# A change to a kernel

A Trainium2 kernel in raw Bass for eight cores. Each change is traced through the code before it is run; then its result is given, and at the end why.

## The inputs

From the reference program:

~~~python
D_MODEL = 1024
BATCH = 8
SEQ = 4096
DEPTH = 1
N_META = 16
SWA_HEADS = 8
SWA_KV_HEADS = 2
SWA_HEAD_DIM = 64
SWA_WIDTH = SWA_HEADS * SWA_HEAD_DIM
SWA_KV_WIDTH = SWA_KV_HEADS * SWA_HEAD_DIM
WINDOW = 128
GLA_HEADS = 4
GLA_WIDTH = D_MODEL - SWA_WIDTH
GLA_V_DIM = GLA_WIDTH // GLA_HEADS
GLA_K_DIM = GLA_V_DIM // 2
GLA_K_WIDTH = GLA_HEADS * GLA_K_DIM
GLA_GATE_RANK = 16
GLA_TAU = 16.0
GLA_CHUNK = 64
D_FF = ((8 * D_MODEL + 3 * 256 - 1) // (3 * 256)) * 256
LN_EPS = 1e-5
RMS_EPS = 1e-6
ALPHA = (2.0 * DEPTH) ** 0.25
BETA = (8.0 * DEPTH) ** -0.25
IN_SPLITS = (SWA_WIDTH, SWA_KV_WIDTH, SWA_KV_WIDTH,
             GLA_K_WIDTH, GLA_K_WIDTH, GLA_WIDTH,
             GLA_WIDTH, GLA_GATE_RANK)
D_IN = int(sum(IN_SPLITS))
NEG_INF = -1e30
def setup_inputs(seed: int = 0) -> dict:
    key = jax.random.key(seed)
    ks = jax.random.split(key, 20)
    f32 = jnp.float32
    nrm = lambda k, shape, s: jax.random.normal(k, shape, dtype=f32) * s
    col_scale = np.ones((D_IN,), dtype=np.float32)
    off = np.concatenate([[0], np.cumsum(IN_SPLITS)])
    col_scale[off[2]:off[3]] = BETA
    col_scale[off[5]:off[6]] = BETA
    return {
        "x": nrm(ks[0], (BATCH, SEQ, D_MODEL), 1.0),
        "meta_tokens": nrm(ks[1], (N_META, D_MODEL), 1.0),
        "ln_in_g": 1.0 + nrm(ks[2], (D_MODEL,), 0.02),
        "ln_in_b": nrm(ks[3], (D_MODEL,), 0.02),
        "w_in": nrm(ks[4], (DEPTH, D_MODEL, D_IN), D_MODEL ** -0.5) * jnp.asarray(col_scale),
        "b_in": nrm(ks[5], (DEPTH, D_IN), 0.02),
        "w_gate_lr2": nrm(ks[6], (DEPTH, GLA_GATE_RANK, GLA_K_WIDTH), GLA_GATE_RANK ** -0.5),
        "b_gate_lr2": nrm(ks[7], (DEPTH, GLA_K_WIDTH), 0.1),
        "attn_sinks": nrm(ks[8], (DEPTH, SWA_HEADS), 0.5),
        "gla_norm_g": 1.0 + nrm(ks[9], (DEPTH, GLA_V_DIM), 0.02),
        "w_out": nrm(ks[10], (DEPTH, D_MODEL, D_MODEL), BETA * D_MODEL ** -0.5),
        "ln1_g": 1.0 + nrm(ks[11], (DEPTH, D_MODEL), 0.02),
        "ln1_b": nrm(ks[12], (DEPTH, D_MODEL), 0.02),
        "w_ffn_gate": nrm(ks[13], (DEPTH, D_MODEL, D_FF), D_MODEL ** -0.5),
        "w_ffn_up": nrm(ks[14], (DEPTH, D_MODEL, D_FF), D_MODEL ** -0.5),
        "w_ffn_down": nrm(ks[15], (DEPTH, D_FF, D_MODEL), BETA * D_FF ** -0.5),
        "ln2_g": 1.0 + nrm(ks[16], (DEPTH, D_MODEL), 0.02),
        "ln2_b": nrm(ks[17], (DEPTH, D_MODEL), 0.02),
    }
~~~

## The kernel

This version passes the check below. Parts that the changes do not touch are left out, as marked.

~~~python
import numpy as np
from contextlib import ExitStack
import ml_dtypes
import concourse.bass as bass
import concourse.mybir as mybir
from concourse.bass_utils import run_bass_kernel_spmd
F32 = mybir.dt.float32
BF16 = mybir.dt.bfloat16
AF = mybir.ActivationFunctionType
ALU = mybir.AluOpType
D = 1024
NM = 16
DFF = 2816
NFC = DFF // 128
ALPHA = 2.0 ** 0.25
LN_EPS = 1e-5
RMS_EPS = 1e-6
TB = 512
LN8 = float(np.log(0.125))
NS = 5
NWI, NWD = 9, 11
C_TRI, C_Q, C_K, C_QG, C_KG, C_GLR, C_GN, C_SINK, C_NH, C_EPS = 0, 128, 136, 138, 140, 142, 143, 144, 152, 156
NC32 = 160
B_ID, B_CUR, B_PREV, B_ONE, B_ONEM = 0, 128, 256, 384, 448
NC16 = 512
V_GLA, V_SWA, V_R = 0, 512, 640
def host_consts():
# ... lines 28 to 42 left out
    for h in range(8):
        qrows[0, h, :] = slopes[h]
        qrows[1, h, :] = -slopes[h] * np.tile(a, TB // 128)
# ... lines 46 to 48 left out
    kb[0, :, :] = np.tile(a, 5)[None, :]
# ... lines 50 to 57 left out
    return c
def front_steps(b):
    s = [(("k", b, 0), 3.5), (("vs", b, 0), 2.0), (("gl", b, 0), 1.8)]
    s += [(("q", b, h), 1.8) for h in range(4)]
    s += [(("lg", b, 0), 1.0), (("lg", b, 1), 1.0), (("sp", b, 0), 0.0)]
    s += [(("q", b, 4), 1.8), (("q", b, 5), 1.8)]
    s += [(("cu", b, 0), 1.0), (("cu", b, 1), 1.0)]
    s += [(("q", b, 6), 1.8), (("q", b, 7), 1.8)]
    s += [(("qg", b, 0), 1.8), (("qg", b, 1), 1.8), (("kg", b, 0), 1.8), (("kg", b, 1), 1.8)]
    s += [(("vg", b, 0), 3.6), (("vg", b, 1), 3.6), (("rg", b, 0), 3.6), (("rg", b, 1), 3.6)]
    return s
def tile_steps(b, j):
    half = ("half", 0, 0)
    s = [("sc", b, 2 * j), half, ("kt", b, j), ("am", b, j), half]
    s += [("ot", b, j - 1)] if j > 0 else []
    s += [half, ("pv", b, 2 * j), half]
    s += [("op", b, j - 1), ("n1", b, j - 1)] if j > 0 else []
    s += [("sc", b, 2 * j + 1), half]
    s += [("m1", b, j - 1)] if j > 0 else []
    s += [("o", b, j), half, half, ("pv", b, 2 * j + 1), ("og", b, j), half]
    return s
def end_steps(b, nblk, dn):
    nxt = b + 1 < nblk
    d = [[dn[n]] if dn else [] for n in range(22)]
    n0 = lambda kind, j: [(kind, b + 1, j)] if nxt else []
    s = [("c1", b, 0), ("c1", b, 1)] + d[0] + [("ot", b, 3)] + d[1] + d[2] + [("op", b, 3), ("n1", b, 3)]
    s += d[3] + [("t1", b, 0)] + d[4] + [("m1", b, 3), ("c1", b, 2)] + d[5] + [("t1", b, 1)] + n0("ln", 0) + d[6] + d[7]
    s += [("c1", b, 3), ("t1", b, 2)] + n0("m0", 0) + d[8] + d[9] + n0("c0", 0) + [("t1", b, 3)] + d[10] + n0("ln", 1)
    s += d[11] + n0("t0", 0) + d[12] + n0("m0", 1) + d[13] + n0("c0", 1) + n0("ln", 2) + d[14] + n0("t0", 1)
    s += d[15] + n0("m0", 2) + n0("ln", 3) + d[16] + n0("c0", 2) + d[17] + n0("m0", 3) + d[18] + n0("t0", 2)
    s += d[19] + n0("c0", 3) + d[20] + d[21] + n0("t0", 3)
    return s
def first_order(nblk):
    casts = [("cf", 0, i) for i in range(NFC + NWD)]
    order = [("set", 0, 0), ("ml", 0, 0), ("lo", 0, 0), ("ln", 0, 0), ("m0", 0, 0), ("ln", 0, 1), ("m0", 0, 1), ("c0", 0, 0),
             ("t0", 0, 0), ("ln", 0, 2), ("m0", 0, 2), ("c0", 0, 1), ("t0", 0, 1), ("ln", 0, 3), ("m0", 0, 3), ("c0", 0, 2),
             ("t0", 0, 2), ("c0", 0, 3), ("t0", 0, 3)]
    steps = [step for step, _ in front_steps(0)]
    steps += [("xl", 1, j) for j in range(4)] if nblk > 1 else []
    for j in range(4):
        steps += [step for step in tile_steps(0, j) if step[0] != "half"]
    steps += end_steps(0, nblk, None)
    for n, step in enumerate(steps):
        order.append(step)
        if n >= 20 and n % 5 == 0:
            order += casts[:1]
            casts = casts[1:]
    return order, casts
def spread(order, casts):
    out, n, need = [], 0, {("gu", i): ("cf", 0, i) for i in range(NFC)}
    need.update({("wd", i): ("cf", 0, NFC + i) for i in range(NWD)})
    for step in order:
        kind, b, i = step
        if kind in ("gg", "gp", "dn"):
            c = need[CHUNK[kind](i)]
            while c in casts:
                out.append(casts.pop(0))
        out.append(step)
        n += 1 if n or kind == "gg" else 0
        if casts and n and n % 2 == 0:
            out.append(casts.pop(0))
    return out
def step_order(nblk):
    order, casts = first_order(nblk)
    for b in range(nblk):
        if b == 1:
            order = spread(order, casts)
        halves = [(kind, b, f) for f in range(NFC) for kind in ("gg", "gp")]
        dn = [("dn", b, i) for i in range(22)]
        norms = [(kind, b - 1, j) for j in range(4) for kind in ("n2", "m2")] if b > 0 else []
        if b + 1 == nblk:
            for n, step in enumerate(halves + dn):
                order += [step] + (norms[:1] if n % 3 == 2 else [])
                norms = norms[1:] if n % 3 == 2 else norms
            continue
        order += [halves.pop(0), halves.pop(0)]
        front = front_steps(b + 1)
        total, at, early = sum(w for _, w in front), 0.0, 10
        for n, (step, w) in enumerate(front):
            order.append(step)
            at += w
            order += norms[:1]
            norms = norms[1:]
            while early > max(0.0, 10 - 10 * at / total):
                order.append(halves.pop(0))
                early -= 1
        order += [("xl", b + 2, j) for j in range(4)] if b + 2 < nblk else []
        for j in range(4):
            for step in tile_steps(b + 1, j):
                order.append(halves.pop(0) if step[0] == "half" else step)
        order += halves + end_steps(b + 1, nblk, dn)
    order += [(kind, nblk - 1, j) for j in range(4) for kind in ("n2", "m2")]
    return order if nblk > 1 else spread(order, casts)
CHUNK = {"k": lambda i: ("wi", 0), "vs": lambda i: ("wi", 0), "q": lambda i: ("wi", 1 + i // 4), "qg": lambda i: ("wi", 3),
         "kg": lambda i: ("wi", 4), "vg": lambda i: ("wi", 5 + i), "rg": lambda i: ("wi", 7 + i), "gg": lambda i: ("gu", i),
         "gp": lambda i: ("gu", i),
         "dn": lambda i: ("wd", i // 2)}
NBANK = {"lo": 1, "k": 2, "vs": 1, "gl": 1, "lg": 1, "cu": 1, "q": 1, "qg": 1, "kg": 1, "vg": 2, "rg": 2, "kt": 1, "am": 1,
         "o": 2, "ot": 1, "op": 2, "t0": 1, "t1": 1, "sc": 3, "pv": 1}
NBANK_META = {"k": 1, "vs": 1, "gl": 1, "lg": 1, "cu": 1, "kg": 2, "vg": 1, "rg": 1}
def weight_plan(order):
    number, chunks, last = {}, [], []
    for step in order:
        kind, b, i = step
        if kind in CHUNK:
# ... lines 163 to 170 left out
    return number, chunks, last
def bank_plan(order):
    banks, n = {}, 0
    for step in order:
        kind, b, i = step
        k = NBANK.get(kind, 0)
        if kind in NBANK_META and b == 0 and (kind not in ("lg", "cu", "kg") or i == 1) and (kind != "rg" or i == 0):
            k += NBANK_META[kind]
        banks[step] = [(n + m) % 4 for m in range(k)]
        n += k
    return banks
def numbered(order, kinds):
    return {step: n for n, step in enumerate(s for s in order if s[0] in kinds)}
class Waits:
    def __init__(self, engine):
        self.engine, self.met = engine, {}
    def wait_ge(self, s, v):
        if v > self.met.get(s.name, 0):
            self.engine.wait_ge(s, v)
            self.met[s.name] = v
def build(nblk):
    S = nblk * TB
    nc = bass.Bass("TRN2", target_bir_lowering=False, dynamic_dma_scratch_size=4096)
    di = lambda n, s, d=F32: nc.dram_tensor(n, s, d, kind="ExternalInput").ap()
# ... lines 195 to 197 left out
    w_in = di("w_in", [NWI, 128, 2048])
    w_glr = di("w_glr", [128, 128])
# ... lines 200 to 209 left out
    out = nc.dram_tensor("out", [S, D], F32, kind="ExternalOutput").ap()
    wi_s = nc.dram_tensor("wi_s", [NWI, 128, 2048], BF16).ap()
    gu_s = nc.dram_tensor("gu_s", [NFC, 128, 2048], BF16).ap()
    wd_s = nc.dram_tensor("wd_s", [NWD, 128, 2048], BF16).ap()
    order = step_order(nblk)
# ... lines 215 to 218 left out
    for step, n in numbered(order, ("t0", "t1")).items():
        assert htn[("c" + step[0][1],) + step[1:]] == n
    wslot = lambda step: wnum[(step[1],) + CHUNK[step[0]](step[2])]
    tok = lambda b, j: 4 * (b % 3) + j
    with ExitStack() as es:
        sb = lambda n, s, d: es.enter_context(nc.sbuf_tensor(n, s, d))
        WS = [sb(f"WS{i}", [128, 2048], BF16) for i in range(NS)]
        W_OUT = sb("W_OUT", [128, 8, D], BF16)
        WGL = sb("WGL", [128, 8, 16], BF16)
        LNC = sb("LNC", [128, 6, D], F32)
        BTOK = sb("BTOK", [128, 1152], F32)
# ... lines 230 to 232 left out
        TOK = [sb(f"TOK{i}", [128, D], F32) for i in range(12)]
        HB = [sb(f"HB{i}", [128, D], BF16) for i in range(2)]
        HT0 = sb("HT0", [128, 8, TB], BF16)
        HMT = sb("HMT", [128, 8, 16], BF16)
        HT1 = sb("HT1", [128, 8, TB], BF16)
        QST = sb("QST", [67, 8, TB], BF16)
        KST = sb("KST", [67, 2, 640], BF16)
        VS = sb("VS", [128, 5, 128], BF16)
        KMT = sb("KMT", [67, 2, 32, 16], BF16)
        VM = sb("VM", [33, 2, 64], BF16)
        PT = sb("PT", [128, 2, TB], BF16)
        PTM = sb("PTM", [33, 2, TB], BF16)
        RDEN = sb("RDEN", [128, 256], F32)
        AT = sb("AT", [128, NFC, TB], BF16)
        SGF = sb("SGF", [128, TB], F32)
        GLR = sb("GLR", [32, TB], F32)
        GLRM = sb("GLRM", [32, 16], F32)
        GE = sb("GE", [128, 4, 256], F32)
        G32 = sb("G32", [128, 4, TB], F32)
        EBL = sb("EBL", [128, 2, 2, 4], F32)
        QTZ = sb("QTZ", [128, 4, TB], BF16)
        KTT = sb("KTT", [128, 2, TB], BF16)
        VG = sb("VG", [128, 4, TB], BF16)
        KH = sb("KH", [128, 2, 128], BF16)
        AM = sb("AM", [128, 4, 128], BF16)
        U = sb("U", [128, 2, 128], F32)
        SBF = sb("SBF", [128, 2, 128], BF16)
        OGB = sb("OGB", [128, TB], BF16)
        OST = sb("OST", [128, 4, TB], BF16)
        OGT = sb("OGT", [128, 4, TB], BF16)
        SQJ = sb("SQJ", [128, TB], BF16)
        SS = sb("SS", [128, 2, 4], F32)
        LNS = [sb(f"LNS{i}", [128, 16], F32) for i in range(4)]
        PB = [es.enter_context(nc.psum_tensor(f"PB{i}", [128, 512], F32)) for i in range(8)]
        PH = [p[:].bitcast(BF16) for p in PB]
        EB1 = G32[:, 0:2, :]
        EB2 = G32[:, 2:4, :]
        TH = [GE[:, 2 * i:2 * i + 2, :] for i in range(2)]
        WX = [AT[:, 4 * i:4 * i + 4, :].rearrange("p a b -> p (a b)") for i in range(4)]
        WOF = TOK[8:12]
        HM = HT1[:].rearrange("p a b -> p (a b)").bitcast(F32)
        XM = HM[0:16, 0:1024]
        GEM = HM[0:16, 1024:1280]
        EB2M = HM[:, 1280:1312].rearrange("p (k t) -> p k t", k=2)
        KTM = HM[:, 1312:1328].bitcast(BF16).rearrange("p (k t) -> p k t", k=2)
        KHM = HM[0:16, 1328:1456].bitcast(BF16)
        VGM = HM[0:16, 1456:1712].bitcast(BF16)
        IDB = C16[:, B_ID:B_ID + 128]
        TRI = C32[:, C_TRI:C_TRI + 128]
        MCUR = C16[:, B_CUR:B_CUR + 128]
        MPREV = C16[:, B_PREV:B_PREV + 128]
        bias = lambda c, rows=slice(0, 128): C32[rows, c:c + 1]
        sem = lambda n: es.enter_context(nc.semaphore(n))
        m_ln0, m_lnc, m_c16, m_c32, m_wg2, m_aug, m_btok, m_wgl, m_wout, m_wof = (
            sem(n) for n in ("m_ln0", "m_lnc", "m_c16", "m_c32", "m_wg2", "m_aug", "m_btok", "m_wgl", "m_wout", "m_wof"))
        m_x = [sem(f"m_x{i}") for i in range(12)]
        m_out = [sem(f"m_out{i}") for i in range(12)]
        m_ws = [sem(f"m_ws{i}") for i in range(NS)]
        m_cast = [sem(f"m_cast{i}") for i in range(6)]
        m_wc = [sem(f"m_wc{i}") for i in range(NWI)]
        m_wb = [sem(f"m_wb{i}") for i in range(NWI)]
        m_meta = sem("m_meta")
        (p_meta, p_ht, p_k, p_vs, p_gl, p_lg, p_cu, p_q, p_qg, p_kg, p_vg, p_rg, p_kt, p_a, p_o, p_u, p_ot, p_op,
         p_sc, p_pv, p_gu, p_dn) = (sem(n) for n in (
            "p_meta", "p_ht", "p_k", "p_vs", "p_gl", "p_lg", "p_cu", "p_q", "p_qg", "p_kg", "p_vg", "p_rg", "p_kt", "p_a",
            "p_o", "p_u", "p_ot", "p_op", "p_sc", "p_pv", "p_gu", "p_dn"))
        (a_set, a_meta, a_hb, a_ht, a_kp, a_k, a_glr, a_ge, a_sp, a_cu, a_q, a_tg, a_kh, a_sq, a_ot, a_pt, a_ptm, a_sg) = (
            sem(n) for n in ("a_set", "a_meta", "a_hb", "a_ht", "a_kp", "a_k", "a_glr", "a_ge", "a_sp", "a_cu", "a_q", "a_tg", "a_kh",
                             "a_sq", "a_ot", "a_pt", "a_ptm", "a_sg"))
        (d_set, d_meta, d_ls, d_lv, d_lt, d_lo, d_vp, d_vs, d_qg, d_kg, d_vg, d_r, d_rg, d_am, d_u, d_sbf, d_og, d_rd, d_ost,
         d_h1, d_sg, d_at, d_hr) = (sem(n) for n in (
            "d_set", "d_meta", "d_ls", "d_lv", "d_lt", "d_lo", "d_vp", "d_vs", "d_qg", "d_kg", "d_vg", "d_r", "d_rg", "d_am", "d_u",
            "d_sbf", "d_og", "d_rd", "d_ost", "d_h1", "d_sg", "d_at", "d_hr"))
        g_set, g_rs, g_se, g_ss, g_pt = (sem(n) for n in ("g_set", "g_rs", "g_se", "g_ss", "g_pt"))
        NDSET = 5
        ncast = lambda name, i: {"gu": 0, "wd": NFC}[name] + i
        block = es.enter_context(nc.Block())
        @block.sync
        def _(sp):
            on = Waits(sp)
            def load_weights(n):
                b, name, i = wchunks[n]
                if n >= NS:
                    kind, lb, li = wlast[n - NS]
                    if n < 2 * NS:
                        on.wait_ge(m_wb[n - NS], 16)
                    if kind in ("vs", "kg") and lb == 0:
                        on.wait_ge(p_meta, {"vs": 3, "kg": 8}[kind])
                    elif kind == "vs":
                        on.wait_ge(p_vs, lb + 1)
# ... lines 323 to 344 left out
            for step in order:
# ... lines 346 to 359 left out
                elif kind == "xl":
# ... lines 361 to 365 left out
                    t = 4 * b + i
                    sp.dma_start(out=TOK[s][:], in_=x[t * 128:(t + 1) * 128, :]).then_inc(m_x[s], 16)
                elif kind in CHUNK and b == 0 and CHUNK[kind](i) == ("wi", kept):
                    c = kept
                    on.wait_ge(m_wc[c], 16)
                    sp.dma_start(out=wi_s[c], in_=WS[c][:] if c < NS else WX[c - NS]).then_inc(m_wb[c], 16)
                    kept += 1
                    if kept == 8:
# ... lines 374 to 380 left out
            for s in range(12):
                on.wait_ge(m_out[s], 16 * ((nblk - 1 - s // 4) // 3 + 1))
        @block.gpsimd
        def _(pool):
            on = Waits(pool)
            def cast(c, o, a):
                if c >= 6:
                    on.wait_ge(m_cast[c % 6], 16 * (c // 6))
                pool.dma_start(out=o, in_=a).then_inc(m_cast[c % 6], 16)
            for step in order:
                kind, b, i = step
                T = 4 * b + i
                if kind == "set":
                    on.wait_ge(m_x[1], 16)
                    for c in range(NS):
                        pool.dma_start(out=WS[c][:], in_=w_in[c]).then_inc(m_wc[c], 16)
                        if c == 0:
                            pool.dma_start(out=WGL[:].rearrange("p k n -> p (k n)"), in_=w_glr).then_inc(m_wgl, 16)
                    for c in range(NS, NWI):
                        pool.dma_start(out=WX[c - NS], in_=w_in[c]).then_inc(m_wc[c], 16)
                    pool.dma_start(out=W_OUT[:, 0:4, :].rearrange("p k n -> p (k n)"), in_=w_out[0]).then_inc(m_wout, 16)
                elif kind == "cf":
                    if i < NFC:
                        cast(i, gu_s[i], w_gu[i])
                    else:
                        cast(i, wd_s[i - NFC], w_fd[i - NFC])
                elif kind in ("ml", "ln", "n1", "n2"):
                    n = lnn[step]
                    L = LNS[n % 4][0:16] if kind == "ml" else LNS[n % 4]
                    on.wait_ge(m_c32, 16)
                    on.wait_ge(d_lv, n + 1)
                    pool.tensor_tensor(out=L[:, 14:15], in0=L[:, 14:15], in1=C32[0:L.shape[0], C_NH:C_NH + 1],
                                       op=ALU.pow).then_inc(g_rs, 1)
                elif kind == "m2":
                    s = tok(b, i)
                    on.wait_ge(d_lo, lnn[("n2", b, i)] + 1)
                    pool.dma_start(out=out[T * 128:(T + 1) * 128, :], in_=TOK[s][:]).then_inc(m_out[s], 16)
                elif kind == "sc":
                    n = 8 * b + i
                    n0 = 2 * n - min(n, 2)
                    nt = 1 if n < 2 else 2
                    for t, m in ((0, MCUR), (1, MPREV))[:nt]:
                        on.wait_ge(m_c16, 16)
                        on.wait_ge(a_pt, n0 + t + 1)
                        v = PT[:, t, :].rearrange("p (g q) -> p g q", g=4)
                        pool.tensor_tensor(out=v, in0=v, in1=m.unsqueeze(1).broadcast_to([128, 4, 128]),
                                           op=ALU.mult).then_inc(g_pt, 1)
                elif kind == "og":
                    on.wait_ge(a_sq, T + 1)
                    pool.tensor_tensor(out=SS[:, T % 2, :], in0=SS[:, T % 2, :], in1=C32[:, C_EPS:C_EPS + 4],
                                       op=ALU.add).then_inc(g_se, 1)
                    on.wait_ge(g_se, T + 1)
                    pool.tensor_tensor(out=SS[:, T % 2, :], in0=SS[:, T % 2, :], in1=C32[:, C_NH:C_NH + 4],
                                       op=ALU.pow).then_inc(g_ss, 1)
        @block.tensor
        def _(pe):
            on = Waits(pe)
            freed = {}
            def bank(k, s, v):
                if k in freed:
                    on.wait_ge(*freed[k])
                freed[k] = (s, v)
                return PB[k]
            def weights(step):
                kind, b, i = step
                if (b,) + CHUNK[kind](i) not in wnum:
                    c = CHUNK[kind](i)[1]
                    on.wait_ge(m_wc[c], 16)
                    return WX[c - NS]
                n = wslot(step)
                if n < NS:
                    on.wait_ge(m_wc[n], 16)
                    return WS[n]
                on.wait_ge(m_ws[n % NS], 16 * (n // NS))
                return WS[n % NS]
            def mm_group(o, pairs):
                n = len(pairs)
                for idx, (l, r) in enumerate(pairs):
                    ins = pe.matmul(o, lhsT=l, rhs=r, start=(idx == 0), stop=(idx == n - 1))
                return ins
            for step in order:
                kind, b, i = step
                T = 4 * b + i
# ... lines 464 to 475 left out
                elif kind in ("t0", "t1"):
# ... lines 477 to 480 left out
                    for kk in range(8):
                        ins = pe.transpose(out=PH[bk[0]][:, kk * 128:(kk + 1) * 128], in_=HB[n % 2][:, kk * 128:(kk + 1) * 128],
                                           identity=IDB)
                    ins.then_inc(p_ht, 1)
                elif kind == "k":
                    W = weights(step)
# ... lines 487 to 490 left out
                    if b == 0:
                        on.wait_ge(a_meta, 2)
                        o = bank(bk[2], a_meta, 4)
                        for k in range(2):
                            ins = mm_group(o[0:64, k * 16:(k + 1) * 16],
                                           [(W[:, kk * 256 + 64 * k:kk * 256 + 64 * k + 64], HMT[:, kk, :]) for kk in range(8)])
                        ins.then_inc(p_meta, 1)
                elif kind == "vs":
                    W = weights(step)
# ... lines 500 to 504 left out
                    if b == 0:
                        o = bank(bk[1], d_meta, 1)
                        mm_group(o[0:16, 0:128], [(HMT[:, kk, :], W[:, kk * 256 + 128:kk * 256 + 256])
                                                  for kk in range(8)]).then_inc(p_meta, 1)
                elif kind == "gl":
                    on.wait_ge(m_wgl, 16)
                    o = bank(bk[0], a_glr, b + 1)
                    mm_group(o[0:16, :], [(WGL[:, kk, :], HT0[:, kk, :]) for kk in range(8)]).then_inc(p_gl, 1)
                    if b == 0:
                        o = bank(bk[1], a_meta, 5)
                        mm_group(o[0:16, 0:16], [(WGL[:, kk, :], HMT[:, kk, :]) for kk in range(8)]).then_inc(p_meta, 1)
                elif kind == "lg":
                    on.wait_ge(m_wg2, 16)
                    on.wait_ge(a_glr, b + 1)
                    on.wait_ge(d_set, NDSET)
                    o = bank(bk[0], a_ge, 2 * b + i + 1)
                    for m in range(2):
                        ins = pe.matmul(o[:, m * 256:(m + 1) * 256], lhsT=GLR[:, (2 * i + m) * 128:(2 * i + m + 1) * 128],
                                        rhs=WG2[:, :], start=True, stop=True)
                    ins.then_inc(p_lg, 1)
                    if b == 0 and i == 1:
                        on.wait_ge(a_meta, 5)
                        o = bank(bk[1], a_meta, 6)
                        pe.matmul(o[0:16, 0:256], lhsT=GLRM[:, :], rhs=WG2[:, :], start=True, stop=True).then_inc(p_meta, 1)
                elif kind == "cu":
                    on.wait_ge(m_c32, 16)
# ... lines 531 to 536 left out
                    if b == 0 and i == 1:
                        on.wait_ge(a_meta, 7)
                        o = bank(bk[1], a_meta, 9)
                        for p in range(2):
                            ins = pe.matmul(o[:, p * 16:(p + 1) * 16], lhsT=GEM[:, p * 128:(p + 1) * 128], rhs=TRI[0:16, 0:16],
                                            start=True, stop=True)
                        ins.then_inc(p_meta, 1)
                elif kind == "q":
                    W = weights(step)
# ... lines 546 to 548 left out
                elif kind in ("qg", "kg"):
                    W = weights(step)
                    o = bank(bk[0], d_qg if kind == "qg" else d_kg, 2 * b + i + 1)
                    mm_group(o[:, :], [(W[:, kk * 256 + 128 * i:kk * 256 + 128 * i + 128], HT0[:, kk, :])
                                       for kk in range(8)]).then_inc(p_qg if kind == "qg" else p_kg, 1)
                    if kind == "kg" and b == 0 and i == 1:
                        o = bank(bk[1], d_meta, 2)
# ... lines 556 to 564 left out
                elif kind in ("vg", "rg"):
                    W = weights(step)
# ... lines 567 to 650 left out
                elif kind == "pv":
# ... lines 652 to 658 left out
                    onem = C16[0:33, B_ONEM:B_ONEM + 64]
                    on.wait_ge(g_pt, n0 + (2 if t > 0 else 1))
                    on.wait_ge(a_ptm, n + 1)
                    on.wait_ge(d_vs, b + 1)
                    on.wait_ge(d_meta, 1)
                    on.wait_ge(d_set, NDSET)
                    pb = bank(bk[0], d_ost, n + 1)
                    for hf in range(2):
# ... lines 667 to 671 left out
                    for hf in range(2):
# ... lines 673 to 676 left out
                        ins = pe.matmul(o, lhsT=onem, rhs=ptm[:, :, hf, :], start=False, stop=True)
                    ins.then_inc(p_pv, 1)
                elif kind == "gg":
                    n = b * NFC + i
                    W = weights(step)
                    on.wait_ge(a_ht, htn[("c1", b, 3)] + 1)
                    o = bank(4 + 2 * (i % 2), d_sg, n + 1)
                    mm_group(o[:, :], [(W[:, kk * 128:(kk + 1) * 128], HT1[:, kk, :]) for kk in range(8)]).then_inc(p_gu, 1)
                elif kind == "gp":
                    n = b * NFC + i
                    W = weights(step)
                    o = bank(5 + 2 * (i % 2), d_at, n + 1)
                    mm_group(o[:, :], [(W[:, 1024 + kk * 128:1024 + (kk + 1) * 128], HT1[:, kk, :]) for kk in range(8)]).then_inc(p_gu, 1)
                elif kind == "dn":
                    n, hf, s = b * 22 + i, i // 11, i % 11
                    W = weights(step)
                    on.wait_ge(d_at, b * NFC + 2 * s + 2)
                    for sub in range(2):
                        fc = 2 * s + sub
                        w0 = (i % 2) * 1024 + sub * 512
                        for j in range(4):
                            if fc == 0:
                                bank(4 + j, d_hr, 8 * b + 4 * hf + j + 1)
                            ins = pe.matmul(PB[4 + j][:, :], lhsT=AT[:, fc, j * 128:(j + 1) * 128], rhs=W[:, w0:w0 + 512],
                                            start=(fc == 0), stop=(fc == NFC - 1))
                    ins.then_inc(p_dn, 1)
        @block.scalar
        def _(act):
            on = Waits(act)
            for step in order:
                kind, b, i = step
                T = 4 * b + i
                bk = banks[step]
                if kind == "lo":
                    on.wait_ge(d_lo, lnn[("ml", 0, 0)] + 1)
                    act.activation(out=HB[1][0:16, :], in_=XM, func=AF.Copy).then_inc(a_meta, 1)
                    on.wait_ge(p_meta, 1)
                    act.activation(out=HMT[:], in_=PH[bk[0]][:, 0:128].rearrange("p (k t) -> p k t", k=8),
                                   func=AF.Copy).then_inc(a_meta, 1)
                    on.wait_ge(m_c32, 16)
                    act.mul(out=C32[0:64, C_Q:C_Q + 8], in_=C32[0:64, C_Q:C_Q + 8], mul=0.125).then_inc(a_set, 1)
                    act.activation(out=C32[32:33, C_SINK:C_SINK + 8], in_=C32[32:33, C_SINK:C_SINK + 8], func=AF.Exp).then_inc(a_set, 1)
                elif kind in ("c0", "c1"):
                    n = htn[step]
                    on.wait_ge(d_lo, lnn[("ln" if kind == "c0" else "n1", b, i)] + 1)
                    on.wait_ge(p_ht, n - 1)
                    on.wait_ge(p_meta, 1)
                    act.activation(out=HB[n % 2][:], in_=TOK[tok(b, i)][:], func=AF.Copy).then_inc(a_hb, 1)
                elif kind in ("t0", "t1"):
                    n = htn[("c" + kind[1], b, i)]
                    dst = HT0 if kind == "t0" else HT1
                    on.wait_ge(p_ht, n + 1)
                    act.activation(out=dst[:, :, i * 128:(i + 1) * 128], in_=PH[bk[0]].rearrange("p (k t) -> p k t", k=8),
                                   func=AF.Copy).then_inc(a_ht, 1)
                elif kind == "k":
# ... lines 732 to 740 left out
                    if b == 0:
                        on.wait_ge(p_meta, 2)
                        for k in range(2):
                            act.activation(out=KMT[0:64, k, :, :], in_=PB[bk[2]][0:64, k * 16:(k + 1) * 16].unsqueeze(1)
                                           .broadcast_to([64, 32, 16]), func=AF.Identity, bias=bias(C_K + k, slice(0, 64)),
                                           scale=1.0).then_inc(a_meta, 1)
                elif kind == "gl":
                    on.wait_ge(p_gl, b + 1)
                    on.wait_ge(a_glr, b)
                    on.wait_ge(d_set, NDSET)
                    act.activation(out=GLR[0:16, :], in_=PB[bk[0]][0:16, :], func=AF.Identity, bias=bias(C_GLR, slice(0, 16)),
                                   scale=1.0).then_inc(a_glr, 1)
                    if b == 0:
                        on.wait_ge(p_meta, 4)
                        act.activation(out=GLRM[0:16, :], in_=PB[bk[1]][0:16, 0:16], func=AF.Identity,
                                       bias=bias(C_GLR, slice(0, 16)), scale=1.0).then_inc(a_meta, 1)
                elif kind == "lg":
# ... lines 758 to 762 left out
                    if b == 0 and i == 1:
                        on.wait_ge(p_meta, 5)
                        act.activation(out=GEM, in_=PB[bk[1]][0:16, 0:256], func=AF.Exp, scale=-1.0).then_inc(a_meta, 1)
                elif kind == "sp":
# ... lines 767 to 771 left out
                elif kind == "cu":
# ... lines 773 to 781 left out
                    if b == 0 and i == 1:
                        on.wait_ge(p_meta, 6)
                        v = PB[bk[1]][:, 0:32].rearrange("p (k t) -> p k t", k=2)
                        act.activation(out=EB2M, in_=v, func=AF.Exp, scale=-1.0).then_inc(a_meta, 1)
# ... lines 786 to 843 left out
        def _(dve):
            on = Waits(dve)
            def norm_first(n, t, L, gain):
                P = t.shape[0]
                on.wait_ge(d_lo, n - 3)
                dve.bn_stats(out=L[:, 0:6], in_=t[:, 0:512])
                dve.bn_stats(out=L[:, 6:12], in_=t[:, 512:1024]).then_inc(d_ls, 1)
                on.wait_ge(d_ls, 2 * n + 1)
                dve.bn_aggr(out=L[:, 12:14], in_=L[:, 0:12]).then_inc(d_ls, 1)
                on.wait_ge(d_ls, 2 * n + 2)
                dve.tensor_scalar(out=L[:, 14:15], in0=L[:, 13:14], scalar1=LN_EPS, scalar2=None, op0=ALU.add).then_inc(d_lv, 1)
                dve.scalar_tensor_tensor(out=t, in0=t, scalar=L[:, 12:13], in1=LNC[0:P, gain, :], op0=ALU.subtract,
                                         op1=ALU.mult).then_inc(d_lt, 1)
            def norm_last(n, t, L, gain):
                P = t.shape[0]
                on.wait_ge(g_rs, n + 1)
                on.wait_ge(d_lt, n + 1)
                dve.scalar_tensor_tensor(out=t, in0=t, scalar=L[:, 14:15], in1=LNC[0:P, gain + 1, :], op0=ALU.mult,
                                         op1=ALU.add).then_inc(d_lo, 1)
            for step in order:
                kind, b, i = step
                T = 4 * b + i
                bk = banks[step]
                if kind == "set":
                    dve.memset(VM[:], 0.0).then_inc(d_set, 1)
                    dve.memset(GLR[:], 1.0).then_inc(d_set, 1)
                    dve.memset(GLRM[:], 1.0).then_inc(d_set, 1)
                    dve.memset(PTM[:], 0.0).then_inc(d_set, 1)
                    dve.memset(QTZ[:], 0.0)
                elif kind == "ml":
                    on.wait_ge(m_meta, 16)
                    on.wait_ge(m_ln0, 32)
                    norm_first(lnn[step], XM, LNS[lnn[step] % 4][0:16], 0)
                elif kind == "lo":
                    n = lnn[("ml", 0, 0)]
                    norm_last(n, XM, LNS[n % 4][0:16], 0)
                    on.wait_ge(d_set, 4)
                    on.wait_ge(a_set, 2)
                    on.wait_ge(m_c16, 16)
                    for h in range(8):
                        k, g = h // 4, h % 4
                        ins = dve.tensor_scalar(out=PTM[32:33, k, g * 128:(g + 1) * 128].rearrange("p (a c) -> p a c", a=2), in0=C16[32:33, B_ONE:B_ONE + 64].unsqueeze(1)
                                                .broadcast_to([1, 2, 64]), scalar1=C32[32:33, C_SINK + h:C_SINK + h + 1],
                                                scalar2=None, op0=ALU.mult)
                    ins.then_inc(d_set, 1)
                elif kind in ("ln", "n1", "n2"):
                    s = tok(b, i)
# ... lines 891 to 893 left out
                    else:
                        on.wait_ge(m_lnc, 64)
                        on.wait_ge(d_h1, 2 * T + 2)
                        if kind == "n2":
                            on.wait_ge(d_hr, 8 * b + 5 + i)
                    norm_first(lnn[step], TOK[s][:], LNS[lnn[step] % 4], {"ln": 0, "n1": 2, "n2": 4}[kind])
                elif kind in ("m0", "m1", "m2"):
                    n = lnn[({"m0": "ln", "m1": "n1", "m2": "n2"}[kind], b, i)]
                    norm_last(n, TOK[tok(b, i)][:], LNS[n % 4], {"m0": 0, "m1": 2, "m2": 4}[kind])
                elif kind == "vs":
# ... lines 904 to 909 left out
                    dve.tensor_tensor(out=VS[:, 1:5, :], in0=PB[bk[0]][:, :].rearrange("p (j c) -> p j c", j=4),
                                      in1=BTOK[:, V_SWA:V_SWA + 128].unsqueeze(1).broadcast_to([128, 4, 128]), op=ALU.add).then_inc(d_vs, 1)
                    if b == 0:
                        on.wait_ge(p_meta, 3)
                        on.wait_ge(d_set, 1)
                        dve.tensor_tensor(out=VM[0:16, :, :], in0=PB[bk[1]][0:16, 0:128].rearrange("p (k d) -> p k d", k=2),
                                          in1=BTOK[0:16, V_SWA:V_SWA + 128].rearrange("p (k d) -> p k d", k=2),
# ... lines 917 to 1003 left out
                elif kind == "pv":
                    n, j, k = 8 * b + i, i // 2, i % 2
                    pb = PB[bk[0]]
                    on.wait_ge(p_pv, n + 1)
                    on.wait_ge(d_ost, n)
                    dve.reciprocal(out=RDEN[:, 0:256], in_=pb[:, 256:512]).then_inc(d_rd, 1)
                    on.wait_ge(d_rd, n + 1)
                    on.wait_ge(p_op, 8 * b)
                    dve.tensor_tensor(out=OST[:, 2 * k:2 * k + 2, j * 128:(j + 1) * 128],
                                      in0=pb[:, 0:256].rearrange("p (a q) -> p a q", a=2),
                                      in1=RDEN[:, 0:256].rearrange("p (a q) -> p a q", a=2), op=ALU.mult).then_inc(d_ost, 1)
                elif kind == "op":
                    for hf in range(2):
                        cs = slice(hf * 512, (hf + 1) * 512)
                        on.wait_ge(p_op, 2 * T + hf + 1)
                        t = TOK[tok(b, i)]
                        dve.scalar_tensor_tensor(out=t[:, cs], in0=t[:, cs], scalar=ALPHA, in1=PB[bk[hf]][:, :],
                                                 op0=ALU.mult, op1=ALU.add).then_inc(d_h1, 1)
                elif kind == "gg":
                    n = b * NFC + i
                    on.wait_ge(a_sg, n + 1)
                    dve.scalar_tensor_tensor(out=SGF[:], in0=SGF[:], scalar=1.0, in1=PB[4 + 2 * (i % 2)][:, :], op0=ALU.add,
                                             op1=ALU.mult).then_inc(d_sg, 1)
                elif kind == "gp":
                    n = b * NFC + i
                    on.wait_ge(p_gu, 2 * n + 2)
                    on.wait_ge(d_sg, n + 1)
                    for c in range(NS, NWI):
                        on.wait_ge(m_wb[c], 16)
                    dve.scalar_tensor_tensor(out=AT[:, i, :], in0=SGF[:], scalar=0.5, in1=PB[5 + 2 * (i % 2)][:, :], op0=ALU.mult,
                                             op1=ALU.mult).then_inc(d_at, 1)
                elif kind == "dn" and i % 11 == 10:
                    hf = i // 11
                    cs = slice(hf * 512, (hf + 1) * 512)
                    on.wait_ge(p_dn, b * 22 + i + 1)
                    for j in range(4):
                        t = TOK[tok(b, j)]
                        on.wait_ge(d_lo, lnn[("n1", b, j)] + 1)
                        dve.scalar_tensor_tensor(out=t[:, cs], in0=t[:, cs], scalar=ALPHA, in1=PB[4 + j][:, :],
                                                 op0=ALU.mult, op1=ALU.add).then_inc(d_hr, 1)
    return nc
def lay_out(inputs, bi):
    f = lambda k: np.asarray(inputs[k], dtype=np.float32)
    c = np.ascontiguousarray
# ... lines 1048 to 1051 left out
    w_in, b_in = f("w_in")[0], f("b_in")[0]
# ... lines 1053 to 1079 left out
def kernel(**inputs):
    Bn, S, _ = np.asarray(inputs["x"]).shape
    nc = build(S // TB)
    in_maps = [lay_out(inputs, bi) for bi in range(Bn)]
    res = run_bass_kernel_spmd(nc, in_maps, core_ids=list(range(Bn)))
    return np.stack([np.asarray(r["out"], dtype=np.float32) for r in res.results], axis=0)
~~~

## The check

Each version is built for the chip and then run in the instruction-level simulator with its race detector on. The run must end, and the outputs must be finite and agree with the reference within bounds. A version can fail by a data race, a semaphore race, a deadlock, NaN or inf, wrong values, a read of memory that it has not written, or a refusal by the build. The simulator fills memory that was never written with NaN and refuses most reads of bytes that still belong to an earlier tile.

## Change 1, to the kernel above

~~~diff
--- before.py
+++ after.py
@@ -89,17 +89,21 @@
     return s
 def first_order(nblk):
     casts = [("cf", 0, i) for i in range(NFC + NWD)]
-    order = [("set", 0, 0), ("ml", 0, 0), ("lo", 0, 0), ("ln", 0, 0), ("m0", 0, 0), ("ln", 0, 1), ("m0", 0, 1), ("c0", 0, 0),
-             ("t0", 0, 0), ("ln", 0, 2), ("m0", 0, 2), ("c0", 0, 1), ("t0", 0, 1), ("ln", 0, 3), ("m0", 0, 3), ("c0", 0, 2),
-             ("t0", 0, 2), ("c0", 0, 3), ("t0", 0, 3)]
-    steps = [step for step, _ in front_steps(0)]
+    e = lambda *kinds: [(k[:2], 0, int(k[2:])) for k in kinds]
+    n0 = lambda kind, j: [(kind, 1, j)] if nblk > 1 else []
+    order = [("set", 0, 0)] + e("ln0", "ln1", "m00", "c00", "ln2", "m01", "t00", "c01", "ln3", "m02", "t01", "c02", "ml0", "m03",
+                                "t02", "lo0", "c03", "t03")
+    steps = [step for step, _ in front_steps(0)][:15]
     steps += [("xl", 1, j) for j in range(4)] if nblk > 1 else []
-    for j in range(4):
-        steps += [step for step in tile_steps(0, j) if step[0] != "half"]
-    steps += end_steps(0, nblk, None)
+    steps += e("sc0", "qg0", "qg1", "pv0", "sc1", "kg0", "kg1", "pv1", "sc2", "vg0", "pv2", "vg1", "sc3", "rg0", "pv3", "rg1")
+    steps += e("sc4", "kt0", "am0", "pv4") + n0("ln", 0) + [("sc", 0, 5), ("o", 0, 0)] + n0("m0", 0) + [("pv", 0, 5), ("og", 0, 0)]
+    steps += e("sc6", "kt1", "am1", "ot0", "pv6", "op0", "n10", "sc7") + [("o", 0, 1)] + e("m10", "pv7", "og1", "c10")
+    steps += e("kt2", "am2", "ot1", "op1", "n11", "t10") + [("o", 0, 2)] + e("m11", "og2", "c11")
+    steps += e("kt3", "am3", "ot2", "op2", "n12", "t11") + [("o", 0, 3)] + e("m12", "og3", "c12")
+    steps += e("ot3", "op3", "n13", "t12", "m13", "c13", "t13")
     for n, step in enumerate(steps):
         order.append(step)
-        if n >= 20 and n % 5 == 0:
+        if n >= 8 and n % (3 if n < 24 else 4) == 0:
             order += casts[:1]
             casts = casts[1:]
     return order, casts
@@ -129,16 +133,26 @@
             for n, step in enumerate(halves + dn):
                 order += [step] + (norms[:1] if n % 3 == 2 else [])
                 norms = norms[1:] if n % 3 == 2 else norms
+            for j in range(4):
+                order += [("dt", b, j)] + [(kind, b, j) for kind in ("n2", "m2")]
             continue
-        order += [halves.pop(0), halves.pop(0)]
+        early = 10
+        if b == 0:
+            for j in range(4):
+                order += [("ln", 1, j)] if j > 0 else []
+                order += [halves.pop(0), halves.pop(0)]
+                order += ([("m0", 1, j)] if j > 0 else []) + [("c0", 1, j), halves.pop(0), ("t0", 1, j)]
+            early = 0
+        else:
+            order += [halves.pop(0), halves.pop(0)]
         front = front_steps(b + 1)
-        total, at, early = sum(w for _, w in front), 0.0, 10
+        total, at, most = sum(w for _, w in front), 0.0, early
         for n, (step, w) in enumerate(front):
             order.append(step)
             at += w
             order += norms[:1]
             norms = norms[1:]
-            while early > max(0.0, 10 - 10 * at / total):
+            while early > max(0.0, most - most * at / total):
                 order.append(halves.pop(0))
                 early -= 1
         order += [("xl", b + 2, j) for j in range(4)] if b + 2 < nblk else []
@@ -146,7 +160,6 @@
             for step in tile_steps(b + 1, j):
                 order.append(halves.pop(0) if step[0] == "half" else step)
         order += halves + end_steps(b + 1, nblk, dn)
-    order += [(kind, nblk - 1, j) for j in range(4) for kind in ("n2", "m2")]
     return order if nblk > 1 else spread(order, casts)
 CHUNK = {"k": lambda i: ("wi", 0), "vs": lambda i: ("wi", 0), "q": lambda i: ("wi", 1 + i // 4), "qg": lambda i: ("wi", 3),
          "kg": lambda i: ("wi", 4), "vg": lambda i: ("wi", 5 + i), "rg": lambda i: ("wi", 7 + i), "gg": lambda i: ("gu", i),
@@ -293,9 +306,9 @@
         m_wb = [sem(f"m_wb{i}") for i in range(NWI)]
         m_meta = sem("m_meta")
         (p_meta, p_ht, p_k, p_vs, p_gl, p_lg, p_cu, p_q, p_qg, p_kg, p_vg, p_rg, p_kt, p_a, p_o, p_u, p_ot, p_op,
-         p_sc, p_pv, p_gu, p_dn) = (sem(n) for n in (
+         p_sc, p_pv, p_gu, p_dn, p_dt) = (sem(n) for n in (
             "p_meta", "p_ht", "p_k", "p_vs", "p_gl", "p_lg", "p_cu", "p_q", "p_qg", "p_kg", "p_vg", "p_rg", "p_kt", "p_a",
-            "p_o", "p_u", "p_ot", "p_op", "p_sc", "p_pv", "p_gu", "p_dn"))
+            "p_o", "p_u", "p_ot", "p_op", "p_sc", "p_pv", "p_gu", "p_dn", "p_dt"))
         (a_set, a_meta, a_hb, a_ht, a_kp, a_k, a_glr, a_ge, a_sp, a_cu, a_q, a_tg, a_kh, a_sq, a_ot, a_pt, a_ptm, a_sg) = (
             sem(n) for n in ("a_set", "a_meta", "a_hb", "a_ht", "a_kp", "a_k", "a_glr", "a_ge", "a_sp", "a_cu", "a_q", "a_tg", "a_kh",
                              "a_sq", "a_ot", "a_pt", "a_ptm", "a_sg"))
@@ -387,17 +400,16 @@
                 if c >= 6:
                     on.wait_ge(m_cast[c % 6], 16 * (c // 6))
                 pool.dma_start(out=o, in_=a).then_inc(m_cast[c % 6], 16)
+            def cast_in(c):
+                pool.dma_start(out=WS[c][:] if c < NS else WX[c - NS], in_=w_in[c]).then_inc(m_wc[c], 16)
             for step in order:
                 kind, b, i = step
                 T = 4 * b + i
                 if kind == "set":
                     on.wait_ge(m_x[1], 16)
-                    for c in range(NS):
-                        pool.dma_start(out=WS[c][:], in_=w_in[c]).then_inc(m_wc[c], 16)
-                        if c == 0:
-                            pool.dma_start(out=WGL[:].rearrange("p k n -> p (k n)"), in_=w_glr).then_inc(m_wgl, 16)
-                    for c in range(NS, NWI):
-                        pool.dma_start(out=WX[c - NS], in_=w_in[c]).then_inc(m_wc[c], 16)
+                    cast_in(0)
+                    pool.dma_start(out=WGL[:].rearrange("p k n -> p (k n)"), in_=w_glr).then_inc(m_wgl, 16)
+                elif kind == "qg" and b == 0 and i == 0:
                     pool.dma_start(out=W_OUT[:, 0:4, :].rearrange("p k n -> p (k n)"), in_=w_out[0]).then_inc(m_wout, 16)
                 elif kind == "cf":
                     if i < NFC:
@@ -411,6 +423,9 @@
                     on.wait_ge(d_lv, n + 1)
                     pool.tensor_tensor(out=L[:, 14:15], in0=L[:, 14:15], in1=C32[0:L.shape[0], C_NH:C_NH + 1],
                                        op=ALU.pow).then_inc(g_rs, 1)
+                    if kind == "ln" and b == 0:
+                        cast_in(2 * i + 1)
+                        cast_in(2 * i + 2)
                 elif kind == "m2":
                     s = tok(b, i)
                     on.wait_ge(d_lo, lnn[("n2", b, i)] + 1)
@@ -516,7 +531,7 @@
                 elif kind == "lg":
                     on.wait_ge(m_wg2, 16)
                     on.wait_ge(a_glr, b + 1)
-                    on.wait_ge(d_set, NDSET)
+                    on.wait_ge(d_set, 3)
                     o = bank(bk[0], a_ge, 2 * b + i + 1)
                     for m in range(2):
                         ins = pe.matmul(o[:, m * 256:(m + 1) * 256], lhsT=GLR[:, (2 * i + m) * 128:(2 * i + m + 1) * 128],
@@ -689,17 +704,28 @@
                     mm_group(o[:, :], [(W[:, 1024 + kk * 128:1024 + (kk + 1) * 128], HT1[:, kk, :]) for kk in range(8)]).then_inc(p_gu, 1)
                 elif kind == "dn":
                     n, hf, s = b * 22 + i, i // 11, i % 11
+                    if b + 1 == nblk and i >= 12:
+                        continue
                     W = weights(step)
+                    own = 0 if b + 1 == nblk and hf == 1 else 4
                     on.wait_ge(d_at, b * NFC + 2 * s + 2)
                     for sub in range(2):
                         fc = 2 * s + sub
                         w0 = (i % 2) * 1024 + sub * 512
                         for j in range(4):
                             if fc == 0:
-                                bank(4 + j, d_hr, 8 * b + 4 * hf + j + 1)
-                            ins = pe.matmul(PB[4 + j][:, :], lhsT=AT[:, fc, j * 128:(j + 1) * 128], rhs=W[:, w0:w0 + 512],
+                                bank(own + j, d_hr, 8 * b + 4 * hf + j + 1)
+                            ins = pe.matmul(PB[own + j][:, :], lhsT=AT[:, fc, j * 128:(j + 1) * 128], rhs=W[:, w0:w0 + 512],
                                             start=(fc == 0), stop=(fc == NFC - 1))
                     ins.then_inc(p_dn, 1)
+                elif kind == "dt":
+                    for m in range(12, 22):
+                        W = weights(("dn", b, m))
+                        for sub in range(2):
+                            fc = 2 * (m - 11) + sub
+                            w0 = (m % 2) * 1024 + sub * 512
+                            ins = pe.matmul(PB[i][:, :], lhsT=AT[:, fc, tc], rhs=W[:, w0:w0 + 512], start=False, stop=(fc == NFC - 1))
+                    ins.then_inc(p_dt, 1)
         @block.scalar
         def _(act):
             on = Waits(act)
@@ -709,6 +735,7 @@
                 bk = banks[step]
                 if kind == "lo":
                     on.wait_ge(d_lo, lnn[("ml", 0, 0)] + 1)
+                    on.wait_ge(p_ht, 2)
                     act.activation(out=HB[1][0:16, :], in_=XM, func=AF.Copy).then_inc(a_meta, 1)
                     on.wait_ge(p_meta, 1)
                     act.activation(out=HMT[:], in_=PH[bk[0]][:, 0:128].rearrange("p (k t) -> p k t", k=8),
@@ -720,7 +747,8 @@
                     n = htn[step]
                     on.wait_ge(d_lo, lnn[("ln" if kind == "c0" else "n1", b, i)] + 1)
                     on.wait_ge(p_ht, n - 1)
-                    on.wait_ge(p_meta, 1)
+                    if n >= 3:
+                        on.wait_ge(p_meta, 1)
                     act.activation(out=HB[n % 2][:], in_=TOK[tok(b, i)][:], func=AF.Copy).then_inc(a_hb, 1)
                 elif kind in ("t0", "t1"):
                     n = htn[("c" + kind[1], b, i)]
@@ -747,7 +775,7 @@
                 elif kind == "gl":
                     on.wait_ge(p_gl, b + 1)
                     on.wait_ge(a_glr, b)
-                    on.wait_ge(d_set, NDSET)
+                    on.wait_ge(d_set, 3)
                     act.activation(out=GLR[0:16, :], in_=PB[bk[0]][0:16, :], func=AF.Identity, bias=bias(C_GLR, slice(0, 16)),
                                    scale=1.0).then_inc(a_glr, 1)
                     if b == 0:
@@ -877,6 +905,7 @@
                 elif kind == "lo":
                     n = lnn[("ml", 0, 0)]
                     norm_last(n, XM, LNS[n % 4][0:16], 0)
+                elif kind == "gl" and b == 0:
                     on.wait_ge(d_set, 4)
                     on.wait_ge(a_set, 2)
                     on.wait_ge(m_c16, 16)
@@ -1032,7 +1061,12 @@
                         on.wait_ge(m_wb[c], 16)
                     dve.scalar_tensor_tensor(out=AT[:, i, :], in0=SGF[:], scalar=0.5, in1=PB[5 + 2 * (i % 2)][:, :], op0=ALU.mult,
                                              op1=ALU.mult).then_inc(d_at, 1)
-                elif kind == "dn" and i % 11 == 10:
+                elif kind == "dt":
+                    on.wait_ge(p_dt, i + 1)
+                    t = TOK[tok(b, i)]
+                    dve.scalar_tensor_tensor(out=t[:, 512:1024], in0=t[:, 512:1024], scalar=ALPHA, in1=PB[i][:, :],
+                                             op0=ALU.mult, op1=ALU.add).then_inc(d_hr, 1)
+                elif kind == "dn" and i % 11 == 10 and not (b + 1 == nblk and i == 21):
                     hf = i // 11
                     cs = slice(hf * 512, (hf + 1) * 512)
                     on.wait_ge(p_dn, b * 22 + i + 1)
~~~

### Trace

1. Hunks in order.
 - `first_order`: new opening order with `ml`/`lo` after the block-0 `ln` steps, `front_steps(0)[:15]`, a hand-written list of block-0 steps, a new cast rhythm.
 - `step_order`: block 0's end is split, with `ln/m0/c0/t0` of block 1 placed between FFN halves; `dt` steps for the last block; the trailing `n2`/`m2` line removed.
 - New semaphore `p_dt`.
 - Pool: `cast_in`, so chunks 1..8 go out after the block-0 `ln` steps; the `w_out[0]` load moves to `qg` 0.
 - PE: `lg` waits `d_set` 3; the last `dn` half uses banks 0..3; `dt` is added.
 - ACT: `lo` gains `p_ht` 2; `c0/c1` wait on `p_meta` only from n = 3; `gl` waits `d_set` 3.
 - DVE: the sink rows of PTM move to `gl`; `dt` gets its residual add; the last `dn` add is excluded.

2. Norm numbering. Printed order: ln0, ln1, m00, ln2, m01, ln3, m02, ml0, m03, lo0. The `ln`/`ml` numbers are ln0..ln3 = 0..3 and ml = 4. The closing steps run m00, m01, m02, m03, lo0, the same sequence, so `d_lo` reaches 1..5 in step. `ml` uses LNS[0] again and `norm_first` waits `d_lo` ≥ 1, which m00 meets. These counts hold.

3. Does an `ln` now read `LNC` before its load? `on.wait_ge(m_ln0, 32)` is printed only under `ml`, which used to come first on DVE. The `ln` branch's own waits are in lines 891 to 893, which are left out. Nothing can be decided there.

4. HB slots with the meta transpose. c00 uses HB[0], c01 HB[1], c02 HB[0] (`p_ht` ≥ 1). `lo` writes HB[1][0:16] after `on.wait_ge(p_ht, 2)`, so t01 has read HB[1]. c03 (n = 3) waits `p_ht` ≥ 2 and `p_meta` ≥ 1, so the meta transpose has read its rows. The `t0` order is 0, 1, 2, 3, as the `assert htn` demands. For n below 3 no meta rows are in HB yet. The added wait closes this one.

5. `d_set`. The memsets increment in DVE order: VM 1, GLR 2, GLRM 3, PTM 4. `gl` and `lg` touch GLR and GLRM only, so 3 covers them. The sink write at `gl` waits `d_set` 4 and `a_set` 2; both `a_set` increments come from ACT's `lo`, before `gl`. `pv` still waits `NDSET` = 5 before it reads PTM. Sound.

6. Weight casts. `cast_in(0)` at `set`; then `ln` i gives 2i+1 and 2i+2: i = 0 gives 1 and 2, i = 3 gives 7 and 8. All nine `m_wc` are served, each to the same WS or WX slot as before.

7. The sliced front. `front_steps(0)` counted by hand: k, vs, gl make 3; q0..q3 make 7; lg0, lg1, sp make 10; q4, q5 make 12; cu0, cu1 make 14; q6 is 15; q7 is 16; qg0 is 17. `[:15]` keeps indices 0 to 14, so its last entry is ("q", 0, 6).

8. Is ("q", 0, 7) added back? The next lists begin `"sc0", "qg0", "qg1", "pv0", "sc1", "kg0", "kg1"`, go on with vg, rg, sc4, kt, am and so on, and no entry starts with `q` followed by 7. `qg0`, `qg1`, `kg0`, `kg1`, `vg0`, `vg1`, `rg0`, `rg1` are all listed, so the hand-written part takes over at index 16 and index 15 falls in the gap. `step_order` adds `front_steps` only for b + 1. Every engine walks this one `order`, so block 0 has seven q steps: no PE product, no ACT write of QST head 7, and one `p_q` and one `a_q` increment fewer.

9. Who needs it. By the layout `QST [67, 8, TB]` and `h // 4`, the sc of odd i (k = 1) takes heads 4..7. Its wait is inside lines 567 to 650 and the q bodies are in left-out lines too, so their exact values are not seen. The printed neighbours count by formulas over the full step set: `2 * b + i + 1` for qg and lg, `b + 1` for gl, `n + 1` with `n = 8 * b + i` for pv. A q count of this form is 8 per block.

10. Consequence under such counts. After block 0's q steps `a_q` is at most 7. A wait for eight heads before ("sc", 0, 1) asks for 8. PE stands there; the q steps of the later blocks, the only further source of `p_q` and hence of `a_q`, lie later in PE's own order. ACT then waits for sc products that never come, Pool's `on.wait_ge(a_pt, n0 + t + 1)` stands, and DVE stands at pv. Even if the odd sc in block 0 did not wait for eight and ran on, the counts of `p_q` and `a_q` would stay one short in block 1, and a stop at block 1's q would be likely. Without a full-count wait ahead of it the odd sc would instead read head 7 of QST, whose rows no q step wrote in block 0: an unwritten read.

11. The rest. `dn` of the last block: PE does m = 0..10 in banks 4..7, m = 11 with `start=True` at fc 0 in banks 0..3, and `dt` adds m = 12..21 to PB[i], fc 2..21, `start=False`. The chunk `i // 2` of those is 6..10: five chunks for NS = 5 slots, so all can stay resident for four passes. The slot that chunk 10 needs was chunk 5's, whose last user in PE terms is dn 11, and `p_dn` is incremented there. `d_hr` is 4 for the first half, then one per `dt`; `n2` asks `8 * b + 5 + i`, matching. DVE reads PB[i] after `p_dt` ≥ i + 1 while PE writes the next bank, so there is no bank collision as the Trainium skill's PSUM page describes it. The name `tc` in `lhsT=AT[:, fc, tc]` is not defined in printed PE lines; lines 464 to 475, at the head of that loop, are left out.

12. Weighing. The missing q7 is certain on every schedule, and it is a lost producer of a counted semaphore. A hang at the first k = 1 score, or at block 1's first q, is the expected first failure. An unwritten read of head 7 would take its place only if no wait ahead of the odd sc of block 0 asked for all eight heads. The unseen `m_ln0` wait of `ln` could bring a race earlier, but nothing printed shows it missing. The forecast is a deadlock.

Verdict before the run: it deadlocks (chance of passing: 3 in 100).

### Result

The version deadlocked.

~~~text
DeadlockException: Deadlock detected!
simulate(): machine quiescent with 5 timeline(s) still parked — deadlock:
  Core 0: PE waits for ACT, ACT waits for PE.
  Core 0: PE is stuck at I-1793 (EventSemaphore, just before kernel.py:658): a_q (Sem197) is 7 and must be >= 8. ACT I-12721 (Activation, kernel.py:822) would add 1, but comes 172 instructions after I-12549, where ACT is stuck; 55 more instructions would add to it.
  Core 0: ACT is stuck at I-12549 (EventSemaphore, just before kernel.py:859): p_sc (Sem182) is 0 and must be >= 1. PE I-1795 (Matmult, kernel.py:658) would add 1, but comes 2 instructions after I-1793, where PE is stuck; 189 more instructions would add to it.
  Core 0: PL is stuck at I-872 (EventSemaphore, just before kernel.py:441): a_pt (Sem202) is 0 and must be >= 1. ACT I-12550 (Activation, kernel.py:859) would add 1, but comes 1 instruction after I-12549, where ACT is stuck; 125 more instructions would add to it.
  Core 0: SP is stuck at I-103 (EventSemaphore, just before kernel.py:356): p_qg (Sem172) is 0 and must be >= 2. PE I-1806 (Matmult, kernel.py:474) would add 1, but comes 13 instructions after I-1793, where PE is stuck; 15 more instructions would add to it.
  Core 0: DVE is stuck at I-14586 (EventSemaphore, just before kernel.py:952): p_qg (Sem172) is 0 and must be >= 1. PE I-1806 (Matmult, kernel.py:474) would add 1, but comes 13 instructions after I-1793, where PE is stuck; 15 more instructions would add to it.
~~~

## Trying a fix

Step 8 found it: with `("q", 0, 7)` absent, `a_q` is 7 and PE must see 8. Since `p_sc` is still 0 and `p_qg` 0, PE stands already at `sc` 0, the first score. The slice must end at 16, which restores every engine's eighth head together.

~~~diff
--- before.py
+++ after.py
@@ -94,5 +94,5 @@
     order = [("set", 0, 0)] + e("ln0", "ln1", "m00", "c00", "ln2", "m01", "t00", "c01", "ln3", "m02", "t01", "c02", "ml0", "m03",
                                 "t02", "lo0", "c03", "t03")
-    steps = [step for step, _ in front_steps(0)][:15]
+    steps = [step for step, _ in front_steps(0)][:16]
     steps += [("xl", 1, j) for j in range(4)] if nblk > 1 else []
     steps += e("sc0", "qg0", "qg1", "pv0", "sc1", "kg0", "kg1", "pv1", "sc2", "vg0", "pv2", "vg1", "sc3", "rg0", "pv3", "rg1")
~~~

Sixteen entries end with `("q", 0, 7)`, and the hand-written list goes on at `sc` 0 and `qg` 0 with nothing doubled, so `a_q` reaches 8 before the scores. The bank and cast positions move by one step, but both are computed from the order. The last block's `dt` steps have not run yet, and the value of `tc` there rests on left-out lines; that is the main risk of wrong values. Chance of passing: 77 in 100.

The patched version passed the check.

The run confirms that one missing step was the fault and that the change's new order, casts and `dt` steps pass together; it was not run on a chip. The patch cures the fault: it restores the producer, gives up no part of the change and loosens no wait. No hunk was tested alone.

## Why change 1 failed

The deciding rule comes from the code and the message: a counted wait is met only if enough producers can run without that wait having been passed first. Before the change, `first_order` took `front_steps(0)` whole, so every counted q step stood in the order by construction. On a chip the same instruction streams wait on the same semaphores, so a hang is expected there too (not run).

The trace in hindsight. The forecast of a deadlock was right. Steps 7 and 8 decided it: the count of `front_steps` and the search for a re-added q7 both hold.

Step 10 is false in two details. It puts PE's stop at ("sc", 0, 1), and step 12 repeats this as the first k = 1 score, but PE stopped at ("sc", 0, 0). It also has DVE stand at pv, but the message has DVE waiting for `p_qg` 1: `qg0` comes before `pv0` in the order, and even after a stop at `sc1` DVE would meet `kg0` before `pv1`.

Steps 9 and 10 rested on left-out lines: the wait for eight heads was inferred from printed formulas. The message confirms the count of eight, and shows that the wait is not confined to scores of odd i. Step 10's alternatives, a stop at block 1's q or an unwritten read, did not come first.

The doubts about `m_ln0` in step 3 and `tc` in step 11 lay in left-out lines; the patched version keeps both places unchanged and passed the check, which says nothing about a chip.

To carry over. When a generated step list is cut by a slice and continued by a hand-written one, count the entries to the cut and check that each original step appears exactly once, against the counted waits on its semaphores.
